# A change to a kernel

A Trainium2 kernel in raw Bass. Each change is traced through the code before it is run; then its result is given, and at the end why.

## The inputs

From the reference program:

~~~python
D_MODEL = 1024
BATCH = 1
SEQ = 256
DEPTH = 2
N_MEM = 256
RMS_EPS = 1e-6
N_SUBNORMS = 6
ML_HEADS = 4
ML_QK_DIM = D_MODEL // 2 // ML_HEADS
ML_V_DIM = D_MODEL // ML_HEADS
ML_CHUNK = 64
ML_GATE_CAP = 15.0
ML_IN_WIDTH = 2 * ML_HEADS * ML_QK_DIM + 2 * D_MODEL + 2 * ML_HEADS
SB_HEADS = 16
SB_HEAD_DIM = D_MODEL // SB_HEADS
SB_BLOCK = 128
XA_HEADS = 4
XA_HEAD_DIM = D_MODEL // XA_HEADS
D_FF = -(-8 * D_MODEL // (3 * 256)) * 256
N_ML_LAYERS = (DEPTH + 1) // 2
N_SB_LAYERS = DEPTH // 2
DEPTH_2 = 1
CHUNK = 64
Q_BLOCK = 128
EPS = 1e-6
HG_HEADS = 4
HG_DK = 128
HG_DV = 128
HG_WIDTH = HG_HEADS * HG_DK
FOX_HEADS = 8
FOX_DH = 64
FOX_WIDTH = FOX_HEADS * FOX_DH
MEM_HEADS = 4
MEM_DH = 128
MEM_WIDTH = MEM_HEADS * MEM_DH
N_BRANCH = 3
D_FF_2 = 2816
CONV_W = 3
IN_SPLITS = (HG_WIDTH, HG_WIDTH, HG_WIDTH, HG_WIDTH,
             FOX_WIDTH, FOX_WIDTH, FOX_WIDTH, FOX_HEADS,
             MEM_WIDTH, N_BRANCH * D_MODEL)
_drawn_inputs = setup_inputs
def setup_inputs(seed=0):
    out = dict(first_inputs(seed))
    for name, value in second_inputs(seed + 1).items():
        if name != "x":
            out[name + "_2"] = value
    return out
def setup_inputs(seed=0):
    import zlib
    import numpy as np
    out = dict(_drawn_inputs(seed))
    spreads = {}
    factors = {'ml_head_gain': 2.983,
     'mem_2': 2.677,
     'norm_mix_g_2': 8.0,
     'norm_mem_g_2': 8.0,
     'hgrn_lb_logits_2': 8.0,
     'hgrn_norm_g_2': 8.0,
     'fox_f_bias_2': 8.0,
     'fox_q_norm_g_2': 8.0,
     'fox_k_norm_g_2': 8.0,
     'mem_q_norm_g_2': 8.0,
     'mem_k_norm_g_2': 8.0,
     'norm_ffn_g_2': 8.0,
     'ffn_conv_b_2': 27.442}
    for name, (base, spread) in spreads.items():
        noise = np.random.default_rng([zlib.crc32(name.encode()), seed]).standard_normal(out[name].shape)
        drawn = base * np.exp(spread * noise) if base else spread * noise
        out[name] = __import__('jax').numpy.asarray(drawn.astype(out[name].dtype))
    for name, factor in factors.items():
        out[name] = (out[name] * factor).astype(out[name].dtype)
    return out
~~~

## The kernel

This version passes the check below. Parts that the changes do not touch are left out, as marked.

~~~python
from contextlib import ExitStack
import concourse.bass as bass
from concourse import mybir
ALU = mybir.AluOpType
ACT = mybir.ActivationFunctionType
AX = mybir.AxisListType
F32 = mybir.dt.float32
BF16 = mybir.dt.bfloat16
F32R = mybir.dt.float32r
U8 = mybir.dt.uint8
EPS = 1e-6
BIG = -1.0e30
D = 1024
NT = 2
FF = 2816
FT = FF // 128
NJ = FT // 2
NRAW = 3
NSP = 4
NAMES = """
# ... lines 21 to 32 stand in the diff
        1), ("am0", 1)),
        "ml_act": (("mlq1", 1), ("ml_ig", 1), ("ml_fg", 1), ("ml_lf", 1), ("mlk1", 1), ("ml_em", 1), ("lb_exp", 1)),
        "ml_dve": (("mlq0", 1), ("ml_b15", 1), ("ml_a", 1), ("ml_d", 1), ("ml_ng", 1), ("mlk0", 1), ("ml_acol", 1),
        ("lb_e", 1)),
        "m2_act": (("mk_act", 1), ("mv_act", 1), ("h_ln", 1), ("hi_act", 1), ("fq_act", 1), ("fk_act", 1), ("f_ln",
        1), ("h_A01", 1), ("fv_act", 1), ("mq_act", 1)),
        "m2_dve": (("mk_dve", 1), ("mv_dve", 1), ("h_k", 1), ("h_G", 1), ("hi_dve", 1), ("fq_dve", 1), ("fk_dve", 1),
        ("f_u", 1), ("f_min", 1), ("f_c", 1), ("f_ng", 1), ("fv_dve", 1), ("f_gq", 1), ("f_cc", 1), ("mq_dve", 1)),
# ... lines 41 to 45 left out
class Piece:
    def __init__(self, n, of, raw, hi, lo):
        self.n, self.of, self.raw, self.hi, self.lo = n, of, raw, hi, lo
class Chunk:
    def __init__(self, n, src, view, pieces, tm_no, cut):
        self.n, self.src, self.view, self.pieces, self.tm_no, self.cut = n, src, view, pieces, tm_no, cut
        self.end = pieces[-1].n + 1
class Rows:
    def __init__(self, h, l, sem, need):
        self.h, self.l, self.sem, self.need, self.met = h, l, sem, need, 0
# ... lines 56 to 60 left out
def build_program(nc, I, out):
    ctx = ExitStack()
    with ctx:
        def sb(name, shape, dt=F32):
            return ctx.enter_context(nc.sbuf_tensor(name, shape, dt))
        ps = ctx.enter_context(nc.psum_tensor("ps", [128, 8, 512], F32))
        raw = sb("raw", [128, NRAW, 2048])
# ... lines 68 to 123 left out
        pieces = []
        def chunk(name, src, cut):
            n = len(order)
            cols, kt = src.shape[1], src.shape[0] // 128
            view = raw[:, n % NRAW, 0:kt * cols].rearrange("p (k c) -> p k c", c=cols)
# ... lines 129 to 220 left out
        S = {}
        for name in NAMES.split():
            S[name] = ctx.enter_context(nc.semaphore(name))
        before = {}
# ... lines 225 to 242 left out
        q3 = reg(0, 1024).rearrange("p (h t) -> p h t", h=4)
# ... lines 244 to 250 left out
        xq = [reg(512 * i, 512).rearrange("p (k t) -> p k t", k=2) for i in range(3)]
# ... lines 252 to 269 left out
        hi = reg(6656, 1024).rearrange("p (t d) -> p t d", t=2)
# ... lines 271 to 284 left out
        mg = reg(8704, 2048).rearrange("p (t d) -> p t d", t=2)
        bt = reg(10752, 1024)
        def sig(i, t):
            return grow[:, i, 512 * t:512 * t + 512] if i < 4 else xn[:, t, 512 * (i - 4):512 * (i - 4) + 512]
        def late(x, L):
            return x.rearrange("p (b h l) -> p b h l", h=2, l=L)[:, :, 1, :]
        def early(x, L):
            return x.rearrange("p (b h l) -> p b h l", h=2, l=L)[:, :, 0, :]
        def half_bank(k, banks):
            return banks[k // 4 * 2 + k % 2], k % 4 // 2
        def tensor_program(pe):
# ... lines 296 to 302 stand in the diff
                            X.met = k + 1
                        pe.matmul(o, p.hi[:, k, :], X.h[:, k, :], start=k == 0, stop=False)
                        pe.matmul(o, p.hi[:, k, :], X.l[:, k, :], start=False, stop=False)
                        m = pe.matmul(o, p.lo[:, k, :], X.h[:, k, :], start=False, stop=k == 7)
                    m.then_inc(S["w_used"], 1)
            def wide(p, X, bank):
                pe.wait_ge(S["w_lo"], p.n + 1)
                for k in range(8):
                    if X.met <= k:
                        pe.wait_ge(X.sem, X.need[k])
                        X.met = k + 1
                    for part in ("hi", "lo") if k == 0 else ("lo", "hi"):
                        if part == "hi":
                            m = pe.matmul(two(ps[:, bank, :]), p.hi[:, k, :], XT2[:, k, :, :], start=k == 0, stop=k == 7)
                        else:
                            pe.matmul(ps[:, bank, 0:256], p.lo[:, k, :], X.h[:, k, :], start=False, stop=False)
                m.then_inc(S["w_used"], 1)
            def tm(name, X, k0, K, banks, second=None):
                for t in range(NT):
                    if t and second:
                        pe.wait_ge(*at(*second))
                    tm_tile(name, X, k0, K, banks[t], t)
            def tm_tile(name, X, k0, K, bank, t):
                o = ps[:, bank, :]
                r = slice(128 * t, 128 * t + 128)
                for i, p in enumerate(C[name].pieces):
                    if not t:
                        pe.wait_ge(S["w_lo"], p.n + 1)
                    for k in range(2):
                        g = k0 + 2 * i + k
                        if X.met <= g:
                            pe.wait_ge(X.sem, X.need[g])
                            X.met = g + 1
                        pe.matmul(o, X.h[:, g, r], p.hi[:, k, :], start=g == 0, stop=False)
                        pe.matmul(o, X.h[:, g, r], p.lo[:, k, :], start=False, stop=False)
                        m = pe.matmul(o, X.l[:, g, r], p.hi[:, k, :], start=False, stop=g == K - 1)
                    if t:
                        m.then_inc(S["w_used"], 1)
                if not t:
                    m.then_inc(S["tm_first"], 1)
            def gate_rows(name, X, bank, m, n):
                p, = C[name].pieces
                pe.wait_ge(S["w_lo"], p.n + 1)
                for j in range(n):
                    o, c = ps[0:m, bank, 256 * j:256 * j + 256], slice(m * j, m * j + m)
                    for k in range(8):
                        pe.matmul(o, p.hi[:, k, c], X.h[:, k, :], start=k == 0, stop=False)
                        pe.matmul(o, p.hi[:, k, c], X.l[:, k, :], start=False, stop=False)
                        t = pe.matmul(o, p.lo[:, k, c], X.h[:, k, :], start=False, stop=k == 7)
                t.then_inc(S["w_used"], 1)
            def turn(src, nk, sem, need, banks, done, own=False):
                for t in range(NT):
                    pe.wait_ge(*at(sem, need[t]))
# ... lines 356 to 372 left out
            def scores(l, h, q, k, nk):
# ... lines 374 to 378 left out
                m.then_inc(S["xs"], 1)
            def weights(l, h):
                pe.wait_ge(S["xp"], 4 * l + h + 1)
                if h:
                    pe.wait_ge(S["xt"], 4 * l + h)
# ... lines 384 to 387 left out
                s.then_inc(S["xw"], 1)
            def outputs(l, h, v, nk):
                pe.wait_ge(S["xt"], 4 * l + h + 1)
                if h:
                    pe.wait_ge(S["xo"], 4 * l + h)
# ... lines 393 to 397 left out
                s.then_inc(S["xv"], 1)
            def cross_attention(l, X, between):
                O = Rows(XTh, XTl, S["xo"], [4 * l + k // 2 + 1 for k in range(8)])
                for i in range(7):
                    if i < 4:
                        if i == 0:
                            pe.wait_ge(X.sem, X.need[2])
                        fm(f"xq{l}_{i}", X, i)
                    if 1 <= i < 5:
# ... lines 407 to 410 left out
                        else:
                            pe.wait_ge(S["xe"], 4 * l + h - 1)
                        pe.wait_ge(S["xq"], 4 * l + h + 1)
                        scores(l, h, xq[h % 3], Kx[:, 2 * h:2 * h + 2, :], 2)
                    if 2 <= i < 6:
                        if i == 2:
                            pe.wait_ge(S["V_dve"], 2 * l + 2)
                            if l:
                                pe.wait_ge(S["m_lo"], 16)
# ... lines 420 to 426 left out
                    if i in (4, 5):
                        out_chunk(f"xo{l}_", i - 4, O)
                out_chunk(f"xo{l}_", 2, O)
                out_chunk(f"xo{l}_", 3, O)
            def feed_forward(f, X):
                def down(j):
# ... lines 433 to 436 left out
                    pp = C[f"d{f}_{j}"].pieces
                    for i, t in ([(0, 0), (1, 0), (0, 1), (1, 1)] if last else [(0, 0), (0, 1), (1, 0), (1, 1)]):
                        p = pp[i]
                        if not t:
                            pe.wait_ge(S["w_lo"], p.n + 1)
                        r = slice(128 * t, 128 * t + 128)
                        for half in range(2):
                            o, c = ps[:, 2 * t + half, :], slice(512 * half, 512 * half + 512)
                            pe.matmul(o, h[:, i, r], p.hi[:, 0, c], start=j == 0 and i == 0, stop=False)
                            pe.matmul(o, h[:, i, r], p.lo[:, 0, c], start=False, stop=False)
                            m = pe.matmul(o, h[:, 2 + i, r], p.hi[:, 0, c], start=False, stop=last and i == 1)
                        if t:
                            m.then_inc(S["w_used"], 1)
                        elif last and i == 1:
                            m.then_inc(S["f_first"], 1)
                for j in range(NJ):
                    if j >= 1:
                        pe.wait_ge(S["f_gate"], NJ * f + j)
                    for i, p in enumerate(C[f"g{f}_{j}"].pieces):
# ... lines 456 to 458 left out
                    elif f == 0:
                        pe.wait_ge(S["K_dve"], 4)
                    elif f == 1:
                        pe.wait_ge(*at("mk_dve", 1))
                        pe.wait_ge(*at("mk_act", 1))
                    for i, p in enumerate(C[f"u{f}_{j}"].pieces):
                        wide(p, X, 6 + i)
                    if j >= 2:
                        down(j - 2)
                down(NJ - 2)
                down(NJ - 1)
            pe.wait_ge(S["g1_in"], 16)
# ... lines 471 to 478 stand in the diff
            pe.wait_ge(*at("mlq0", 1))
            fm("mlk1", X, 0)
            pe.wait_ge(*at("mlq1", 1))
            tm("mlv0a", X, 0, 8, (1, 2), ("ml_fg", 1))
            tm("mlv0b", X, 4, 8, (1, 2))
            pe.wait_ge(*at("ml_a", 1))
            pe.wait_ge(*at("ml_d", 1))
# ... lines 486 to 488 left out
            m.then_inc(S["ml_cols"], 1)
# ... lines 490 to 492 left out
            for h in (1, 2, 3, 0):
# ... lines 494 to 502 left out
                pe.matmul(ps[:, b, 256:384], sel, ng[:, 128:256], start=False, stop=True,
                          skip_group_check=True).then_inc(S["ml_log"], 1)
            pe.wait_ge(*at("mlk1", 1))
            tm_tile("mlv1a", X, 0, 8, 0, 1)
            pe.wait_ge(S["ml_dec"], 4)
# ... lines 508 to 513 left out
            pe.wait_ge(S["m_lo"], 4)
            for h in range(4):
                b = 4 + h
                pe.matmul(ps[:, b, 0:256], k3[:, h, 0:128], q3[:, h, :], start=True, stop=True)
                pe.matmul(ps[:, b, 256:384], k3[:, h, 128:256], q3[:, h, 128:256], start=True, stop=True).then_inc(S["ml_qk"], 1)
            pe.wait_ge(S["mlv_act"], 1)
            tm("mlo0a", X, 0, 8, (1, 2), ("mlv_dve", 1))
            pe.wait_ge(S["ml_p"], 4)
            mem_rows(0, 1)
            tm("mlo0b", X, 4, 8, (1, 2))
            pe.wait_ge(S["mlv_act"], 2)
            tm("mlo1a", X, 0, 8, (3, 0), ("mlv_dve", 2))
            tm("mlo1b", X, 4, 8, (3, 0))
            M = Rows(memTh, memTl, S["m_lo"], [k + 1 for k in range(8)])
            pe.wait_ge(S["m_lo"], 8)
            pe.wait_ge(*at("v_ones", 1))
            for h in range(4):
                pe.matmul(ps[:, 4 + h, 0:257], DP[:, h, 0:128], V4[:, 0, h, 0:257], start=True, stop=True).then_inc(S["ml_num"], 1)
            pe.wait_ge(S["ml_og"], 4)
            keys(0, 0, 0, M)
            pe.wait_ge(S["ml_hs"], 1)
            for h in range(4):
                pe.matmul(ps[:, 4 + h, 0:257], DP[:, h, 128:256], V4[:, 0, h, 0:257], start=True, stop=False)
                pe.matmul(ps[:, 4 + h, 0:257], DP[:, h, 256:384], V4[:, 1, h, 0:257], start=False, stop=True).then_inc(S["ml_num"], 1)
# ... lines 538 to 540 left out
            pe.wait_ge(S["ml_hs"], 2)
# ... lines 542 to 547 left out
            pe.wait_ge(S["z_lo"], 3)
# ... lines 549 to 559 left out
            pe.wait_ge(S["xe"], 4)
# ... lines 561 to 574 left out
            def sb_scores(p):
# ... lines 576 to 583 left out
                m.then_inc(S["sb_z"], 1)
            def sb_weights(p):
                pe.wait_ge(S["sb_sp"], p + 1)
# ... lines 587 to 592 left out
                m.then_inc(S["sb_w"], 1)
            def sb_values(p):
                c = 256 * (p % 2)
                pe.wait_ge(S["sb_a"], p + 1)
# ... lines 597 to 603 left out
                m.then_inc(S["sb_v"], 1)
            for i in range(10):
                if i == 0:
                    pe.wait_ge(X.sem, X.need[2])
# ... lines 608 to 617 left out
                if i == 2:
                    pe.wait_ge(S["sb_k"], 2)
                    fm("sbq2", X, 0)
                if i == 3:
                    pe.wait_ge(S["sbv_dve"], 1)
                    fm("sbk2", X, 1)
                    pe.wait_ge(S["sbv_act"], 1)
                    fm("sbq3", X, 2)
                if i == 4:
                    pe.wait_ge(S["sb_q"], 3)
                    tm("sbv1a", X, 0, 8, (0, 1), ("sb_k", 3))
                    tm("sbv1b", X, 4, 8, (0, 1))
                if i == 5:
                    pe.wait_ge(S["sb_q"], 4)
                    fm("sbk3", X, 2)
                if i == 6:
                    pe.wait_ge(S["sbv_act"], 2)
                    keys(1, 3, 1, M)
                if i == 7:
                    pe.wait_ge(S["sbv_dve"], 2)
                    out_chunk("sbo", 0, sb_O, ("sb_k", 4))
                if i < 8:
                    if i >= 2:
                        pe.wait_ge(S["sb_a"], i - 1)
                    if i % 2 == 0:
                        pe.wait_ge(S["sb_q"], i // 2 + 1)
                        pe.wait_ge(S["sb_k"], i // 2 + 1)
# ... lines 645 to 650 left out
                if i >= 2:
                    p = i - 2
                    if p % 4 == 0:
                        pe.wait_ge(S["sbv_dve"], p // 4 + 1)
                        pe.wait_ge(S["sbv_act"], p // 4 + 1)
                    if p >= 2 and p % 2 == 0:
                        pe.wait_ge(S["sb_lo"], p // 2)
                    sb_values(p)
            pe.wait_ge(S["sb_lo"], 4)
# ... lines 660 to 668 left out
            def mem2_half(part):
# ... lines 670 to 673 left out
                else:
                    pe.wait_ge(S["m_lo"], 12)
# ... lines 676 to 692 left out
            def level(j, i):
                n = 128 if i == 7 else 64
                b0 = 4 + 2 * (j % 2)
                if i == 7:
                    pe.wait_ge(*at("h_k", 1))
                    pe.wait_ge(S["h_q"], 2)
                    pair = [(k8[:, g, :], q8[:, g, :]) for g in range(8)]
                else:
# ... lines 701 to 708 left out
                    pair = [(g, late(g, 1 << i)) for g in g8]
# ... lines 710 to 768 left out
            pe.wait_ge(S["ya_lo"], 4)
# ... lines 770 to 824 left out
            pe.wait_ge(S["yb_lo"], 1)
# ... lines 826 to 841 left out
            pe.wait_ge(S["yb_lo"], 2)
# ... lines 843 to 846 left out
            for i in range(7):
# ... lines 848 to 860 left out
                if 1 <= i < 5:
# ... lines 862 to 867 left out
                    if h >= 2:
                        pe.wait_ge(S["xe"], 8 + h - 1)
# ... lines 870 to 874 left out
            pe.wait_ge(S["mg0"], 1)
            tm("br10a", Yb, 0, 4, (2, 3), ("mg0", 2))
            pe.wait_ge(S["mg0"], 3)
            tm("br20a", Yc, 0, 4, (0, 1), ("mg0", 4))
            pe.wait_ge(S["mt"], 1)
            tm("br11a", Yb, 0, 4, (2, 3), ("mt", 2))
            turn(mg[:, :, 0:512], 4, "mg", (3, 4), (4, 5, 6, 7), "mT_T", own=True)
            pe.wait_ge(S["mt"], 3)
            tm("br21a", Yc, 0, 4, (0, 1), ("mt", 4))
            Xm = Rows(XTh, XTl, S["mT_lo"], [k + 1 for k in range(8)])
            pe.wait_ge(S["mt"], 7)
            out_chunk("mo", 0, Xm, ("mt", 5))
            turn(mg[:, :, 512:1024], 4, "mg", (7, 8), (4, 5, 6, 7), "mT_T", own=True)
            pe.wait_ge(S["mt"], 8)
            out_chunk("mo", 1, Xm, ("mt", 6))
            out_chunk("mo", 2, Xm)
            out_chunk("mo", 3, Xm)
            X = norm_rows(7)
            feed_forward(2, X)
        def scalar_program(act):
            made = [0]
            own = [0]
# ... lines 897 to 903 stand in the diff
                    act.activation(p.hi, p.raw, ACT.Copy).then_inc(S["w_hi"], 1)
                    made[0] += 1
            def past(name):
                hi_to(end(name) + NSP)
            def step(i):
                own[0] += 1
                i.then_inc(S["act_step"], 1)
                return own[0]
            def squares(no):
                for t in range(NT):
                    if no == 0:
                        act.wait_ge(S[f"x_in{t}"], 16)
                    else:
                        act.wait_ge(S["resid"], 2 * no - 1 + t)
                    act.activation(xn[:, t, :], xr[:, t, :], ACT.Square, accum_out=n_st[no][t][0]).then_inc(S["n_sq"], 1)
            def mem_squares(i):
                for t in range(NT):
                    act.wait_ge(S[f"mem{i}_in{t}"], 16)
                    act.activation(mem_n[i][:, t, :], mem_tm[:, t, :], ACT.Square, accum_out=m_st[i][t][0]).then_inc(S["m_sq"], 1)
            def norm_hi(no, g):
                for k in range(8):
                    b, half = half_bank(k, (0, 1, 2, 3))
                    act.wait_ge(S["n_T"], 8 * no + k + (1 if half else 3))
                    if half:
                        act.wait_ge(S["n_lo"], 8 * no + k - 1)
                    act.activation(XTh[:, k, :], ps[:, b, 256 * half:256 * half + 256], ACT.Copy,
                                   scale=g[:, k:k + 1]).then_inc(S["n_hi"], 1)
            def mem_hi(i, part, g):
                for k in range(4):
                    b, half = half_bank(k, (6, 7))
                    act.wait_ge(S["m_T"], 8 * i + 4 * part + k + (1 if half else 3))
                    if half:
                        act.wait_ge(S["m_lo"], 8 * i + 4 * part + k - 1)
                    act.activation(memTh[:, 4 * part + k, :], ps[:, b, 256 * half:256 * half + 256], ACT.Copy,
                                   scale=g[:, 4 * part + k:4 * part + k + 1]).then_inc(S["m_hi"], 1)
            def post_squares(i, first, second):
                for t in range(NT):
                    sem, v = (first, second)[t]
                    act.wait_ge(*at(sem, v))
                    act.activation(heads(xn[:, t, :], 2), ps[:, 2 * t:2 * t + 2, :], ACT.Square,
                                   accum_out=pa_st[i][t][0]).then_inc(S["pa_sq"], 1)
            def evac(dst, name, bank, sem, t=1):
                act.wait_ge(*((S["w_used"], end(name)) if t else (S["tm_first"], C[name].tm_no)))
                act.activation(dst, ps[:, bank, :], ACT.Copy).then_inc(S[sem], 1)
            def through(dst, f, name, banks, sem):
                for t in range(NT):
                    act.wait_ge(*((S["w_used"], end(name)) if t else (S["tm_first"], C[name].tm_no)))
                    act.activation(dst(t), ps[:, banks[t], :], f).then_inc(S[sem], 1)
            def exps(l, h, scale):
                act.wait_ge(S["xm"], 4 * l + h + 1)
# ... lines 954 to 957 left out
                e.then_inc(S["xe"], 1)
            def weights(l, h):
                act.wait_ge(S["xw"], 4 * l + h + 1)
                act.activation(PT_of[l][h % 2], two(ps[:, 6, :]), ACT.Copy).then_inc(S["xt"], 1)
            def outputs(l, h, nk, dst):
                act.wait_ge(S["xv"], 4 * l + h + 1)
                act.activation(dst[:, h * nk:h * nk + nk, :].rearrange("p a t -> p (a t)"), ps[:, 7, 0:256 * nk],
                               ACT.Copy).then_inc(S["xo_hi"], 1)
# ... lines 966 to 980 left out
            def feed_forward(f):
# ... lines 982 to 995 left out
                for j in range(NJ):
# ... lines 997 to 1000 left out
                    if j >= 3:
                        act.wait_ge(S["w_used"], end(f"d{f}_{j - 3}"))
# ... lines 1003 to 1019 left out
            act.wait_ge(S["w_used"], end("mlq1"))
            act.activation(q3[:, 2:4, :], two(ps[:, 1, :]), ACT.Copy).then_inc(S["mlq1"], 1)
            past("mlg")
            act.wait_ge(S["w_used"], end("mlg"))
# ... lines 1024 to 1031 left out
            act.wait_ge(S["w_used"], end("mlk1"))
# ... lines 1033 to 1037 left out
            for n, h in enumerate((1, 2, 3, 0)):
                act.wait_ge(S["ml_log"], n + 1)
                act.activation(DP[:, h, 0:256], ps[:, 4 + h, 0:256], ACT.Exp, bias=acol[:, h:h + 1])
                act.activation(DP[:, h, 256:384], ps[:, 4 + h, 256:384], ACT.Exp, bias=acol[:, 8 + h:9 + h]).then_inc(S["ml_dec"], 1)
            act.wait_ge(S["tm_first"], C["mlv0b"].tm_no)
            act.activation(V4[:, 0, 0:2, 0:256], two(ps[:, 1, :]), ACT.Copy).then_inc(S["mlv_act"], 1)
# ... lines 1044 to 1047 left out
            act.wait_ge(S["tm_first"], C["mlv1b"].tm_no)
            act.activation(V4[:, 0, 2:4, 0:256], two(ps[:, 3, :]), ACT.Copy).then_inc(S["mlv_act"], 1)
# ... lines 1050 to 1054 left out
            act.wait_ge(S["m_x"], 2)
# ... lines 1056 to 1058 left out
            for t in range(NT):
                act.wait_ge(S["ml_hs"], t + 1)
# ... lines 1061 to 1068 left out
            act.wait_ge(S["w_used"], end("K0_1"))
# ... lines 1070 to 1073 left out
            for k in range(8):
                b, half = half_bank(k, (0, 1, 2, 3))
                act.wait_ge(S["z_T"], k + (1 if half else 3))
                if half:
                    act.wait_ge(S["z_lo"], k - 1)
                act.activation(XTh[:, k, :], ps[:, b, 256 * half:256 * half + 256], ACT.Copy,
                               scale=g[:, k:k + 1]).then_inc(S["z_hi"], 1)
# ... lines 1081 to 1087 left out
            act.wait_ge(S["w_used"], end("K0_3"))
# ... lines 1089 to 1099 left out
            act.wait_ge(S["w_used"], end("K1_1"))
# ... lines 1101 to 1111 left out
            def sb_q(c):
# ... lines 1113 to 1116 left out
            for i in range(10):
# ... lines 1118 to 1135 left out
                if i == 6:
                    past("K1_3")
                    act.wait_ge(S["w_used"], end("K1_3"))
# ... lines 1139 to 1141 left out
                if i < 8:
                    b, s = 4 + 2 * (i % 2), Sp[i % 3]
                    act.wait_ge(S["sb_z"], i + 1)
                    act.wait_ge(S["act_step"], step(act.activation(s, ps[:, b:b + 2, 0:384], ACT.Abs)))
                    act.wait_ge(S["act_step"], step(act.activation(s, s, ACT.Exp, scale=-1.0)))
                    act.activation(s, s, ACT.Ln, bias=1.0).then_inc(S["sb_ln"], 1)
                if 1 <= i < 9:
                    p = i - 1
                    b = 4 + 2 * (p % 2)
                    act.wait_ge(S["sb_w"], i)
                    act.activation(Aw[p % 2], ps[:, b:b + 2, 0:384], ACT.Exp).then_inc(S["sb_a"], 1)
                if i >= 2 and i % 2:
                    p = i - 2
                    act.wait_ge(S["sb_v"], p + 1)
                    act.activation(Oh2[p // 2], two(ps[:, 3, :]), ACT.Copy).then_inc(S["sb_hi"], 1)
# ... lines 1157 to 1181 left out
            for i in range(2):
                past(f"hq{i}")
                act.wait_ge(S["w_used"], end(f"hq{i}"))
                act.activation(hq[:, 2 * i:2 * i + 2, :], two(ps[:, i, :]), ACT.Silu).then_inc(S["h_q"], 1)
            for i in range(2):
                past(f"hf{i}")
                act.wait_ge(S["w_used"], end(f"hf{i}"))
# ... lines 1189 to 1196 left out
            def head_squares(n, sems):
                src, nh = hn_src[n]
                for t in range(NT):
                    act.wait_ge(*at(sems[t], 1))
                    act.activation(sqa[n][:, 512 * t:512 * t + 512], src[:, t, :], ACT.Square).then_inc(S["hn_sq"], 1)
            def turned(dst, bank, half, sem, need, done, **scale):
                act.wait_ge(*at(sem, need))
# ... lines 1204 to 1234 left out
            for t in range(NT):
                act.wait_ge(S["h_o"], t + 1)
                act.activation(KQ[0][:, 512 * t:512 * t + 512], ps[:, 6 + t, :], ACT.Square).then_inc(S["ho_sq"], 1)
# ... lines 1238 to 1240 left out
            for k in range(4):
                b, half = half_bank(k, (4, 5))
                if half:
                    act.wait_ge(S["ya_lo"], k - 1)
# ... lines 1245 to 1274 left out
            def fox_outputs(g):
                act.wait_ge(S["fx_v"], g + 1)
                act.activation(ybh[:, 2 * g:2 * g + 2, :], two(ps[:, 4, :]), ACT.Copy).then_inc(S["yb_hi"], 1)
# ... lines 1278 to 1318 left out
            for k in range(4):
                turned(XTh[:, k, :], 4 + k, 0, "mT_T", k + 1, "mT_hi")
            past("mo0")
            for k in range(4):
                turned(XTh[:, 4 + k, :], 4 + k, 0, "mT_T", 4 + k + 1, "mT_hi")
            past("mo2")
            for half in range(2):
                c = slice(512 * half, 512 * half + 512)
                for t in range(NT):
                    act.wait_ge(S["mo_add"], 2 * half + t + 1)
                    act.activation(xn[:, t, c], xr[:, t, c], ACT.Square, scale=D ** -0.5,
                                   accum_out=half_sq[t][half]).then_inc(S["half_sq"], 1)
            past("mo3")
            norm_hi(7, gain2(32))
            act.wait_ge(S["gains"], 3)
            feed_forward(2)
        def vector_program(dve):
            made = [0]
            own = [0]
# ... lines 1338 to 1345 stand in the diff
            def step(i):
                own[0] += 1
                i.then_inc(S["dve_step"], 1)
                return own[0]
            def gain_columns(i):
                n, o, b = ((96, 0, 6), (53, 96, 6), (88, 149, 4))[i]
                dve.wait_ge(S["gains_T"], i + 1)
                dve.tensor_copy(gcol[:, o:o + n], ps[:, b, 0:n]).then_inc(S["gains"], 1)
            def normed(no):
                for t in range(NT):
                    dve.wait_ge(S["n_r"], 2 * no + t + 1)
                    dve.tensor_scalar(xn[:, t, :], xr[:, t, :], n_st[no][t][2], None, ALU.mult).then_inc(S["n_x"], 1)
            def mem_normed(i):
                for t in range(NT):
                    dve.wait_ge(S["m_r"], 2 * i + t + 1)
                    dve.tensor_scalar(mem_n[i][:, t, :], mem_tm[:, t, :], m_st[i][t][2], None, ALU.mult).then_inc(S["m_x"], 1)
            def rest(h, l, bank, half, g, sem, need, done):
                dve.wait_ge(*at(sem, need))
                dve.scalar_tensor_tensor(l, ps[:, bank, 256 * half:256 * half + 256], g, h.bitcast(F32), ALU.mult,
                                         ALU.subtract).then_inc(S[done], 1)
            def norm_lo(no, g):
                for k in range(8):
                    b, half = half_bank(k, (0, 1, 2, 3))
                    rest(XTh[:, k, :], XTl[:, k, :], b, half, g[:, k:k + 1], "n_hi", 8 * no + k + 1, "n_lo")
            def mem_lo(i, part, g):
                for k in range(4):
                    b, half = half_bank(k, (6, 7))
                    n = 4 * part + k
                    rest(memTh[:, n, :], memTl[:, n, :], b, half, g[:, n:n + 1], "m_hi", 8 * i + n + 1, "m_lo")
            def post_add(i):
                for t in range(NT):
                    dve.wait_ge(S["pa_sq"], 2 * i + t + 1)
                    dve.wait_ge(S[f"row_in{i}"], 16)
                    dve.tensor_tensor(heads(xn[:, t, :], 2), ps[:, 2 * t:2 * t + 2, :], heads(grow[:, i % 4, :], 2),
                                      ALU.mult).then_inc(S["pa_m"], 1)
                    dve.wait_ge(S["pa_m"], 2 * i + t + 1)
                    dve.wait_ge(S["pa_r"], 2 * i + t + 1)
                    dve.scalar_tensor_tensor(xr[:, t, :], xn[:, t, :], pa_st[i][t][2], xr[:, t, :], ALU.mult,
                                             ALU.add).then_inc(S["resid"], 1)
            def plain_add(first, second):
                for t in range(NT):
                    dve.wait_ge(S[(first, second)[t][0]], (first, second)[t][1])
                    dve.tensor_tensor(heads(xr[:, t, :], 2), heads(xr[:, t, :], 2), ps[:, 2 * t:2 * t + 2, :],
                                      ALU.add).then_inc(S["resid"], 1)
            def pair(dst, name, bank, sem):
                dve.wait_ge(S["w_used"], end(name))
                dve.tensor_copy(dst, two(ps[:, bank, :])).then_inc(S[sem], 1)
            def first_tile(dst, name, bank, sem):
                dve.wait_ge(S["tm_first"], C[name].tm_no)
                dve.tensor_copy(dst, ps[:, bank, :]).then_inc(S[sem], 1)
            def soft(l, h, scale):
                nm, ns, sm, ri = xa_st[l][h]
                P = P_of[l][h % 3]
                dve.wait_ge(S["xs"], 4 * l + h + 1)
                dve.wait_ge(S["dve_step"], step(dve.tensor_reduce(nm, two(ps[:, 4 + h % 2, :]), AX.X, ALU.max, negate=True)))
                dve.tensor_scalar(ns, nm, scale, None, ALU.mult).then_inc(S["xm"], 1)
                dve.wait_ge(S["xe"], 4 * l + h + 1)
                dve.wait_ge(S["dve_step"], step(dve.reciprocal(ri, sm)))
                dve.tensor_tensor(P, P, ri.unsqueeze(2).to_broadcast([128, 2, 256]), ALU.mult).then_inc(S["xp"], 1)
            def outputs(l, h, nk, dh, dl):
                dve.wait_ge(S["xo_hi"], 4 * l + h + 1)
                dve.tensor_tensor(dl[:, h * nk:h * nk + nk, :].rearrange("p a t -> p (a t)"), ps[:, 7, 0:256 * nk],
                                  dh[:, h * nk:h * nk + nk, :].rearrange("p a t -> p (a t)").bitcast(F32),
                                  ALU.subtract).then_inc(S["xo"], 1)
            def cross_attention(l, between):
                for i in range(7):
                    if i < 4:
                        past(f"xq{l}_{i}")
                        pair(xq[i % 3], f"xq{l}_{i}", i, "xq")
# ... lines 1415 to 1420 left out
                    if i in (4, 5):
                        past(f"xo{l}_{i - 4}")
                past(f"xo{l}_2")
            def feed_forward(f):
                for j in range(NJ):
                    e = NJ * f + j + 1
                    past(f"g{f}_{j}")
                    dve.wait_ge(S["w_used"], end(f"g{f}_{j}"))
# ... lines 1429 to 1440 left out
                    dve.wait_ge(S["w_used"], end(f"u{f}_{j}"))
# ... lines 1442 to 1446 left out
                    dve.tensor_tensor(Hr[j % 3][:, 2:4, :].rearrange("p a t -> p (a t)"), f_prod[j % 2],
                                      Hr[j % 3][:, 0:2, :].rearrange("p a t -> p (a t)").bitcast(F32),
                                      ALU.subtract).then_inc(S["f_lo"], 1)
                    if j >= 2:
                        past(f"d{f}_{j - 2}")
                past(f"d{f}_{NJ - 2}")
            gain_columns(0)
            normed(0)
            lo_to(2)
# ... lines 1456 to 1462 stand in the diff
            dve.tensor_scalar(b15[0:4, :], gb[0:4, 0:2], 1.0 / 15.0, None, ALU.mult).then_inc(S["ml_b15"], 1)
            dve.wait_ge(*at("ones", 1))
            dve.wait_ge(*at("ml_lf", 1))
            dve.wait_ge(S["dve_step"], step(dve.tensor_tensor_scan(spc, onesf[0:4, :], fg, 0.0, ALU.mult, ALU.add)))
            dve.scalar_tensor_tensor(av, ig, 15.0, spc, ALU.mult, ALU.add).then_inc(S["ml_a"], 1)
            dve.wait_ge(*at("ml_a", 1))
            dve.wait_ge(S["dve_step"], step(dve.tensor_tensor_scan(mv_, av, av, 0.0, ALU.max, ALU.max)))
            dve.tensor_tensor(dv, spc, mv_, ALU.subtract).then_inc(S["ml_d"], 1)
            dve.tensor_scalar(ng, mv_, -1.0, None, ALU.mult).then_inc(S["ml_ng"], 1)
            past("mlk0")
            pair(k3[:, 0:2, :], "mlk0", 3, "mlk0")
# ... lines 1474 to 1477 left out
            dve.wait_ge(S["ml_cols"], 1)
            dve.tensor_copy(acol, ps[:, 4, 0:16]).then_inc(S["ml_acol"], 1)
            dve.wait_ge(S["w_used"], end("mlv0b"))
            dve.tensor_copy(V4[:, 1, 0:2, 0:256], two(ps[:, 2, :])).then_inc(S["mlv_dve"], 1)
# ... lines 1482 to 1485 left out
            for h in range(4):
                dve.wait_ge(S["ml_qk"], h + 1)
                dve.wait_ge(S["ml_dec"], 4)
                dve.scalar_tensor_tensor(DP[:, h, :], ps[:, 4 + h, 0:384], 128.0 ** -0.5, DP[:, h, :], ALU.mult,
                                         ALU.mult).then_inc(S["ml_p"], 1)
            dve.wait_ge(S["w_used"], end("mlv1b"))
            dve.tensor_copy(V4[:, 1, 2:4, 0:256], two(ps[:, 0, :])).then_inc(S["mlv_dve"], 1)
# ... lines 1493 to 1497 left out
            dve.tensor_tensor(lb_e[:, 0:4], l0, lb_mx, ALU.subtract)
            dve.tensor_tensor(lb_e[:, 4:8], l1, lb_mx, ALU.subtract).then_inc(S["lb_e"], 1)
# ... lines 1500 to 1506 left out
            for t in range(NT):
                dn, rd, dm = den_st[t]
                hs = heads(xn[:, t, :], 4)
                dve.wait_ge(S["ml_num"], 4 * t + 4)
# ... lines 1511 to 1516 left out
                dve.tensor_tensor(hs, ps[:, 4:8, 0:256], rd.unsqueeze(2).to_broadcast([128, 4, 256]),
                                  ALU.mult).then_inc(S["ml_hs"], 1)
                dve.wait_ge(S["h_r"], t + 1)
                dve.wait_ge(S["ml_og"], 4)
# ... lines 1521 to 1523 left out
                z.then_inc(S["ml_z"], 1)
# ... lines 1525 to 1564 left out
            def sb_k(c):
                past(f"sbk{c}")
                pair(kT[:, 2 * c:2 * c + 2, :], f"sbk{c}", (1, 0, 1, 2)[c], "sb_k")
            for i in range(10):
# ... lines 1569 to 1590 left out
                if i < 8:
                    b, s = 4 + 2 * (i % 2), Sp[i % 3]
                    dve.wait_ge(S["sb_ln"], i + 1)
                    dve.scalar_tensor_tensor(s, ps[:, b:b + 2, 0:384], 0.0, s, ALU.max, ALU.add).then_inc(S["sb_sp"], 1)
                if i >= 2 and i % 2:
                    p = (i - 2) // 2
                    dve.wait_ge(S["sb_hi"], p + 1)
                    dve.tensor_tensor(Ol2[p], two(ps[:, 3, :]), Oh2[p].bitcast(F32), ALU.subtract).then_inc(S["sb_lo"], 1)
# ... lines 1599 to 1638 left out
            def decayed(i):
# ... lines 1640 to 1644 left out
                dve.tensor_tensor(kq.rearrange("p (b c) -> p b c", c=2 * L), gr,
                                  gr[:, :, L - 1:L].to_broadcast([128, 512 // L, 2 * L]), ALU.subtract).then_inc(S["h_d"], 1)
# ... lines 1647 to 1662 left out
            def head_sums(n):
                src, nh = hn_src[n]
                for t in range(NT):
                    dve.wait_ge(S["hn_sq"], 2 * n + t + 1)
                    dve.tensor_reduce(hn_st[n][t][0], heads(sqa[n][:, 512 * t:512 * t + 512], nh), AX.X,
                                      ALU.add).then_inc(S["hn_ss"], 1)
            def head_scaled(n, done):
                src, nh = hn_src[n]
                for t in range(NT):
                    dve.wait_ge(S["hn_r"], 2 * n + t + 1)
# ... lines 1673 to 1675 left out
            def turned(dst, bank, g, sem, done):
                for k in (0, 2):
                    dve.wait_ge(*at(sem, 3))
# ... lines 1679 to 1704 left out
            dve.tensor_tensor(kq7[:, :, 0, :], G4[:, :, 0, :], G4[:, :, 0, 127:128].to_broadcast([128, 4, 128]),
                              ALU.subtract).then_inc(S["h_d"], 1)
# ... lines 1707 to 1712 left out
            dve.wait_ge(S["w_used"], end("ff"))
# ... lines 1714 to 1718 left out
            dve.wait_ge(S["dve_step"], step(dve.scalar_tensor_tensor(fl, fl, 0.0, fc, ALU.min, ALU.subtract)))
# ... lines 1720 to 1724 left out
            for t in range(NT):
                dve.wait_ge(S["ho_sq"], t + 1)
                dve.tensor_reduce(ho_st[t][0], heads(KQ[0][:, 512 * t:512 * t + 512], 4), AX.X, ALU.add).then_inc(S["ho_ss"], 1)
            head_sums(1)
            for t in range(NT):
                o = KQ[0][:, 512 * t:512 * t + 512]
                dve.wait_ge(S["ho_r"], t + 1)
# ... lines 1732 to 1755 left out
            def fox_max(g):
# ... lines 1757 to 1759 left out
                for t in range(NT):
# ... lines 1761 to 1763 left out
                    dve.tensor_tensor(m, fcol, m, ALU.subtract).then_inc(S["fx_m"], 1)
# ... lines 1765 to 1776 left out
            def fox_outputs(g):
                dve.wait_ge(S["yb_hi"], g + 1)
                dve.tensor_tensor(ybl[:, 2 * g:2 * g + 2, :], two(ps[:, 4, :]), ybh[:, 2 * g:2 * g + 2, :].bitcast(F32),
                                  ALU.subtract).then_inc(S["yb_lo"], 1)
# ... lines 1781 to 1797 left out
            def branch(name, i, banks, dst, sem):
                for t in range(NT):
                    dve.wait_ge(*((S["w_used"], end(name)) if t else (S["tm_first"], C[name].tm_no)))
                    dve.wait_ge(S["gate"], 2 * i + t + 1)
                    dve.tensor_tensor(dst(t), ps[:, banks[t], :], sig(i, t), ALU.mult).then_inc(S[sem], 1)
            def first_branch(half, banks):
                branch(f"br0{half}a", half, banks, lambda t: mg[:, t, 512 * half:512 * half + 512], "mg0")
            def next_branch(name, i, banks, n):
                for t in range(NT):
                    dve.wait_ge(*((S["w_used"], end(name)) if t else (S["tm_first"], C[name].tm_no)))
                    dve.wait_ge(S["gate"], 2 * i + t + 1)
                    if n:
                        dve.wait_ge(S["mg"], 2 * n - 1 + t)
                    dve.tensor_tensor(bt[:, 512 * t:512 * t + 512], ps[:, banks[t], :], sig(i, t), ALU.mult).then_inc(S["mt"], 1)
# ... lines 1812 to 1833 left out
            for k in range(4):
                rest(XTh[:, 4 + k, :], XTl[:, 4 + k, :], 4 + k, 0, 1.0, "mT_hi", 4 + k + 1, "mT_lo")
            past("mo2")
            for half, name in enumerate(("mo2", "mo3")):
                c = slice(512 * half, 512 * half + 512)
                for t in range(NT):
                    dve.wait_ge(*((S["w_used"], end(name)) if t else (S["tm_first"], C[name].tm_no)))
                    dve.tensor_tensor(xr[:, t, c], xr[:, t, c], ps[:, 2 * t + half, :], ALU.add).then_inc(S["mo_add"], 1)
# ... lines 1842 to 1845 left out
            plain_add(("f_first", 3), ("w_used", end(f"d2_{NJ - 1}")))
        def gpsimd_program(pool):
            own = [0]
            def step(i):
                own[0] += 1
                i.then_inc(S["pool_step"], 1)
                return own[0]
            def rstd(stat3, n, cnt, sem, need, done):
                ss, m, r = stat3
                pool.wait_ge(*at(sem, need))
                pool.wait_ge(S["pool_step"], step(pool.tensor_scalar(m, ss, 1.0 / cnt, EPS, ALU.mult, ALU.add)))
                pool.tensor_tensor(r, m, mhalf[:, 0:n], ALU.pow).then_inc(S[done], 1)
            def norm(no):
                for t in range(NT):
                    rstd(n_st[no][t], 1, D, "n_sq", 2 * no + t + 1, "n_r")
            def mem_norm(i):
                for t in range(NT):
                    rstd(m_st[i][t], 1, D, "m_sq", 2 * i + t + 1, "m_r")
            def post_norm(i):
                for t in range(NT):
                    rstd(pa_st[i][t], 1, D, "pa_sq", 2 * i + t + 1, "pa_r")
# ... lines 1867 to 1869 left out
            def head_norm(n):
                nh = hn_src[n][1]
                for t in range(NT):
                    rstd(hn_st[n][t], nh, 512 // nh, "hn_ss", 2 * n + t + 1, "hn_r")
            pool.memset(ident[:, :], 0.0)
            z = step(pool.memset(identb[:, :], 0.0))
            pool.memset(mhalf[:, :], -0.5).then_inc(S["mhalf"], 1)
            pool.wait_ge(S["pool_step"], z)
            pool.affine_select(ident[:, :], ident[:, :], [[-1, 128]], ALU.not_equal, 1.0, base=0,
# ... lines 1879 to 1884 stand in the diff
                pool.wait_ge(S["pool_step"], step(pool.memset(m[:, :], 0.0)))
                pool.affine_select(m[:, :], m[:, :], [[st_, 128]], ALU.is_ge, BIG, base=base,
                                   channel_multiplier=cm).then_inc(S["masks"], 1)
            z = step(pool.memset(triN[:, :], -1.0))
            pool.memset(onesf[:, :], 1.0).then_inc(S["ones"], 1)
            pool.memset(onesN[:, :], -1.0).then_inc(S["ones"], 1)
            pool.wait_ge(S["pool_step"], z)
            pool.affine_select(triN[:, :], triN[:, :], [[-1, 128]], ALU.is_ge, 0.0, base=0,
# ... lines 1893 to 1895 left out
            pool.wait_ge(S["pool_step"], z)
            for i in range(7):
                L = 1 << i
                v = late(lf[:, i, :], L)
                pool.wait_ge(S["pool_step"], step(pool.memset(v, 1.0)))
                pool.wait_ge(S["pool_step"], step(pool.affine_select(
# ... lines 1902 to 1904 left out
            pool.wait_ge(S["pool_step"], z)
# ... lines 1906 to 1928 left out
            pool.wait_ge(S["pa_m"], 2)
# ... lines 1930 to 1932 left out
            pool.wait_ge(S["pa_m"], 4)
# ... lines 1934 to 1938 left out
            pool.wait_ge(S["m_x"], 2)
# ... lines 1940 to 1947 left out
            pool.wait_ge(S["w_used"], end("hq0"))
# ... lines 1949 to 1958 left out
            for t in range(NT):
                rstd(ho_st[t], 4, 128, "ho_ss", t + 1, "ho_r")
# ... lines 1961 to 1963 left out
            for n, half in enumerate((0, 0, 1, 1)):
                for t in range(NT):
                    dst = mg[:, t, 512 * half:512 * half + 512]
                    pool.wait_ge(S["mt"], 2 * n + t + 1)
                    pool.wait_ge(S["mg0"], 2 * half + t + 1)
                    if n:
                        pool.wait_ge(S["mg"], 2 * n + t - 1)
                    pool.tensor_tensor(dst, dst, bt[:, 512 * t:512 * t + 512], ALU.add).then_inc(S["mg"], 1)
            for t in range(NT):
                ss, m, r = n_st[7][t]
                pool.wait_ge(S["half_sq"], 3 + t)
                pool.wait_ge(S["pool_step"], step(pool.tensor_scalar(m, half_sq[t][0], half_sq[t][1], EPS, ALU.add, ALU.add)))
                pool.tensor_tensor(r, m, mhalf[:, 0:1], ALU.pow).then_inc(S["n_r"], 1)
        def sync_program(sp):
            for t in range(NT):
                sp.dma_start(xr[:, t, :], x2[:, t, :]).then_inc(S[f"x_in{t}"], 16)
# ... lines 1980 to 1986 stand in the diff
            for t in range(NT):
                sp.wait_ge(S["resid"], 13 + t)
                sp.dma_start(o2[:, t, :], xr[:, t, :]).then_inc(S["out"], 16)
            sp.wait_ge(S["out"], 32)
        block = ctx.enter_context(nc.Block())
        @block.sync
        def _(e):
            sync_program(e)
# ... lines 1995 to 2025 left out
~~~

## The check

Each version is built for the chip and then run in the instruction-level simulator with its race detector on. The run must end, and the outputs must be finite and agree with the reference within bounds. A version can fail by a data race, a semaphore race, a deadlock, NaN or inf, wrong values, a read of memory that it has not written, or a refusal by the build. The simulator fills memory that was never written with NaN and refuses most reads of bytes that still belong to an earlier tile.

## Change 1, to the kernel above

~~~diff
--- before.py
+++ after.py
@@ -21,12 +21,12 @@
 K_act K_dve V_act V_dve act_step constants dve_step f_act f_cols f_conv f_first f_gate f_hi f_lo f_prod
 f_tap2 f_up fb_in fx_e fx_m fx_p fx_pa fx_pd fx_s fx_t fx_v g1_in g2_in g3_in gains gains_T gate gb_in h_A
 h_A01m h_cp h_d h_e h_f h_m1 h_m2 h_n h_o h_q h_r h_sq h_z half_sq heads_T heads_a heads_d heads_n hg_act
-hn_r hn_sq hn_ss ho_r ho_sq ho_ss m2_act m2_dve mT_T mT_hi mT_lo m_T m_hi m_lo m_r m_sq m_x mem0_in0 mem0_in1
-mem1_in0 mem1_in1 mg mg0 ml_act ml_cols ml_dec ml_dve ml_hs ml_log ml_num ml_og ml_p ml_qk ml_z mlv_act
-mlv_dve mo_add mt n_T n_hi n_lo n_r n_sq n_x out pa_m pa_r pa_sq pool_step resid row_in0 row_in1 row_in2
-row_in3 row_in4 row_in5 sb_a sb_hi sb_k sb_ln sb_lo sb_q sb_sp sb_v sb_w sb_z sbv_act sbv_dve tm_first w_hi
-w_lo w_raw0 w_raw1 w_raw2 w_used x_in0 x_in1 xe xm xo xo_hi xp xq xs xt xv xw ya_hi ya_lo yb_hi yb_lo z_T
-z_hi z_lo
+hn_r hn_sq hn_ss ho_r ho_sq ho_ss lo_first m2_act m2_dve mT_T mT_hi mT_lo m_T m_hi m_lo m_r m_sq m_x mem0_in0
+mem0_in1 mem1_in0 mem1_in1 mg mg0 ml_act ml_cols ml_dec ml_dve ml_hs ml_log ml_num ml_og ml_p ml_qk ml_z
+mlv_act mlv_dve mo_add mt n_T n_hi n_lo n_r n_sq n_x out pa_m pa_r pa_sq pool_step resid row_in0 row_in1
+row_in2 row_in3 row_in4 row_in5 sb_a sb_hi sb_k sb_ln sb_lo sb_q sb_sp sb_v sb_w sb_z sbv_act sbv_dve
+tm_first w_first w_hi w_lo w_raw0 w_raw1 w_raw2 w_used x_in0 x_in1 xe xm xo xo_hi xp xq xs xt xv xw ya_hi
+ya_lo yb_hi yb_lo z_T z_hi z_lo
 """
 SHARED = {
         "constants": (("mhalf", 1), ("ident", 1), ("identb", 1), ("masks", 3), ("ones", 3), ("levels", 1), ("v_ones",
@@ -296,7 +296,10 @@
             def fm(name, X, bank):
                 for i, p in enumerate(C[name].pieces):
                     o = ps[:, bank, 256 * i:256 * i + 256]
-                    pe.wait_ge(S["w_lo"], p.n + 1)
+                    if p.n == 1:
+                        pe.wait_ge(S["lo_first"], 1)
+                    else:
+                        pe.wait_ge(S["w_lo"], p.n + 1)
                     for k in range(8):
                         if X.met <= k:
                             pe.wait_ge(X.sem, X.need[k])
@@ -471,8 +474,8 @@
             pe.wait_ge(*at("ident", 1))
             pe.transpose(ps[:, 6, 0:96], grows[0:96, 0, :], ident[0:96, 0:96]).then_inc(S["gains_T"], 1)
             X = norm_rows(0)
-            pe.wait_ge(S["n_lo"], 3)
-            fm("mlq0", X, 0)
+            pe.wait_ge(S["n_lo"], 2)
+            fm("mlq0", X, 4)
             fm("mlq1", X, 1)
             gate_rows("mlg", X, 2, 4, 2)
             fm("mlk0", X, 3)
@@ -897,7 +900,9 @@
             def hi_to(n):
                 while made[0] < min(n, len(pieces)):
                     p = pieces[made[0]]
-                    if p.n == 0 or pieces[p.n - 1].of != p.of:
+                    if p.n == 0:
+                        act.wait_ge(S["w_first"], 16)
+                    elif p.n == 1 or pieces[p.n - 1].of != p.of:
                         act.wait_ge(S[f"w_raw{p.of % NRAW}"], 16 * (p.of // NRAW + 1))
                     if p.n >= NSP:
                         act.wait_ge(S["w_used"], p.n - NSP + 1)
@@ -1338,8 +1343,11 @@
             def lo_to(n):
                 while made[0] < min(n, len(pieces)):
                     p = pieces[made[0]]
-                    dve.wait_ge(S["w_hi"], p.n + 1)
-                    dve.tensor_tensor(p.lo, p.raw, p.hi.bitcast(F32), ALU.subtract).then_inc(S["w_lo"], 1)
+                    if p.n == 2:
+                        dve.wait_ge(S["lo_first"], 1)
+                    if p.n != 1:
+                        dve.wait_ge(S["w_hi"], p.n + 1)
+                        dve.tensor_tensor(p.lo, p.raw, p.hi.bitcast(F32), ALU.subtract).then_inc(S["w_lo"], 2 if p.n == 2 else 1)
                     made[0] += 1
             def past(name):
                 lo_to(end(name) + NSP)
@@ -1456,7 +1464,7 @@
             norm_lo(0, gain1(0, 0))
             lo_to(4)
             past("mlq0")
-            pair(q3[:, 0:2, :], "mlq0", 0, "mlq0")
+            pair(q3[:, 0:2, :], "mlq0", 4, "mlq0")
             past("mlq1")
             past("mlg")
             dve.wait_ge(S["gb_in"], 32)
@@ -1879,6 +1887,9 @@
                                channel_multiplier=1).then_inc(S["ident"], 1)
             pool.wait_ge(*at("mhalf", 1))
             norm(0)
+            second = pieces[1]
+            pool.wait_ge(S["w_hi"], 2)
+            pool.tensor_tensor(second.lo, second.raw, second.hi.bitcast(F32), ALU.subtract).then_inc(S["lo_first"], 1)
             pool.affine_select(identb[:, :], identb[:, :], [[-1, 128]], ALU.not_equal, 1.0, base=0,
                                channel_multiplier=1).then_inc(S["identb"], 1)
             for m, cm, st_, base in ((mInc, -1, 1, 0), (mStr, -1, 1, -1), (mRow, 1, -1, 0)):
@@ -1980,7 +1991,12 @@
             for c in order:
                 if c.n >= NRAW:
                     sp.wait_ge(S["w_lo"], order[c.n - NRAW].end)
-                sp.dma_start(c.view, c.src.rearrange("(k p) c -> p k c", p=128)).then_inc(S[f"w_raw{c.n % NRAW}"], 16)
+                src, sem = c.src.rearrange("(k p) c -> p k c", p=128), S[f"w_raw{c.n % NRAW}"]
+                if c.n == 0:
+                    sp.dma_start(c.pieces[0].raw, src[:, :, 0:128]).then_inc(S["w_first"], 16)
+                    sp.dma_start(c.pieces[1].raw, src[:, :, 128:256]).then_inc(sem, 16)
+                    continue
+                sp.dma_start(c.view, src).then_inc(sem, 16)
                 if c is C["mlg"]:
                     for t in range(NT):
                         sp.dma_start(mem_tm[:, t, :], m1[:, t, :]).then_inc(S[f"mem0_in{t}"], 16)
~~~

### Trace

1. The hunks, in order.
 - `NAMES` gains `lo_first` and `w_first`.
 - PE `fm` waits on `lo_first` for piece 1 instead of `w_lo`.
 - PE start: `n_lo` wait 3 becomes 2, and mlq0 goes to bank 4 instead of 0.
 - ACT `hi_to`: piece 0 waits `w_first`, piece 1 waits `w_raw0`.
 - DVE `lo_to`: piece 1 is skipped; piece 2 waits `lo_first` and adds 2 to `w_lo`.
 - DVE `pair` for mlq0 reads bank 4.
 - Pool, after `norm(0)`, makes the low part of piece 1.
 - SP splits the DMA of chunk 0 in two.

2. Names. Counting the printed names gives 147 before and 149 after. The Trainium skill's overview gives 256 semaphores per NeuronCore; some of them are reserved, and the two extra names likely fit in the rest.

3. Chunk 0 layout. mlq0 is the first matrix PE uses, and `fm` puts piece i at columns `256 * i` of one bank, so it has two pieces of 128 columns over k = 0..7. A slot holds 2048 words, that is 8 × 256. The new DMAs move `src[:, :, 0:128]` and `src[:, :, 128:256]`, both [128, 8, 128], into the matching piece views. Does `continue` drop anything? The rest of the loop body is `sp.dma_start(c.view, src)`, which the two new DMAs replace, and the `mlg` branch, which ends the hunk, and chunk 0 is not mlg. Nothing is lost.

4. ACT and raw data. Piece 0 waits `w_first` ≥ 16, fed by its own DMA alone. Piece 1 takes the `elif p.n == 1` branch: `w_raw0` ≥ 16 × (0 // 3 + 1) = 16, fed by the second DMA alone. Piece 2 has a different `of`, so it waits `w_raw1` ≥ 16. Chunk 3 later raises `w_raw0` from 16 to 32, and its pieces wait 32. Can chunk 3's increment mix with the 16? Its DMA first waits `w_lo` ≥ `order[0].end` = 2, which lies behind ACT's read of piece 1. The counts stay separate.

5. `w_lo` by hand. Piece 0: DVE waits `w_hi` ≥ 1, and the count goes 0 to 1. Piece 1: only `made` advances. Piece 2: DVE waits `lo_first` ≥ 1 and `w_hi` ≥ 3, and the count goes 1 to 3. Piece 3 makes 4, and piece n thereafter n + 1. Consumers of pieces 2 and later wait `p.n + 1`, so they see the old numbers. Chunk 3's wait for 2 is met at 3, after DVE has seen Pool finish; Pool's read of raw slot 0 is therefore ordered before the overwrite. One engine alone increments `w_lo`, so no second source can meet the wait. Is an increment of 2 legal? The Trainium skill's overview says compute semaphores go by 1, in contrast to DMA's 16; no printed line shows a larger compute step either way. This stays a small risk of refusal, not a shown fault.

6. Pool's new instruction. `pool.wait_ge(S["w_hi"], 2)` sits behind ACT's conversion of piece 1, which itself sits behind the DMA, so raw and hi are both written. All operands are SBUF pieces that DVE handled before, and the Trainium skill's GPSIMD page lists `TENSOR_TENSOR` on that engine; PSUM is not touched. The subtraction is of fp32 views, the same arithmetic. Each core works its own partitions, and no input comes from a preceding Pool instruction, so the page's warning on consecutive Pool instructions does not bite. The following `affine_select` touches `identb` only.

7. Reuse of split slot 1. Piece 5 shares it (NSP = 4). ACT waits `w_used` ≥ 2 before writing hi. PE raises that to 2 only after using piece 1, for which it waited `lo_first`. Pool's read of hi and write of lo are thus before ACT's write, and DVE's write of lo for piece 5 follows `w_hi` ≥ 6 and its own `lo_first` wait. Closed through two paths.

8. Deadlock question: could Pool stall before producing something ACT needs in order to reach `w_hi` = 2? Pool has already done `norm(0)`, which supplies `n_r`, and `ident` and `mhalf` come earlier. The delayed items are `identb`, masks and the rest. ACT's body around piece 1 is left out, but before the change DVE's `lo_to(2)` stood ahead of `norm_lo` and needed `w_hi` = 2, so ACT reaches it without any `n_lo`. ACT's printed waits for pieces 0 and 1 are DMA only. DVE waits `lo_first` in `lo_to(4)`, after `norm_lo`, when Pool's two inputs need nothing more from DVE. No cycle appears.

9. PE's start wait. The transposes of `norm_rows(0)` fill banks 0 to 3: k = 0 and 2 in bank 0, k = 1 and 3 in bank 1. The old value 3 freed bank 0 before mlq0. Bank 4 needs no such wait, as `n_lo` consumers read banks 0 to 3 and the printed gains transpose uses bank 6. Does mlq1 still find bank 1 clear, since k = 3 is drained only at `n_lo` = 4? `fm` for mlq0 runs k = 0..7 with `X.wait` on `X.need[k]`.

10. Correction to that wording: the lines are `if X.met <= k: pe.wait_ge(X.sem, X.need[k])`. Rows for norm 0 is left out, but a product of `X.l[:, 7, :]` in mlq0 requires the eighth low row, so `n_lo` = 8 is passed before mlq1. Banks 1, 2, 3 and, for mlk1, bank 0 are then drained.

11. Bank 4 afterwards. DVE's `pair(..., "mlq0", 4, "mlq0")` waits `w_used` ≥ `end("mlq0")` = 2 and copies 512 columns. The next printed PE use of bank 4 is the `ml_cols` group, read by `dve.tensor_copy(acol, ps[:, 4, 0:16])`; PE passes `pe.wait_ge(*at("mlq0", 1))` before mlk1, well ahead. `gain_columns` index 2 also uses bank 4, but no third gains transpose appears among the printed PE lines up to mlv0b. Within mlq0, piece 1's `start` clears the bank's bits after piece 0's group has finished, so no sum is lost.

12. Weighing. Counters, slot reuse, DMA split and bank move all hold. The riskiest new access is Pool's read of raw and hi with its write of lo: `w_hi` ≥ 2 closes the inputs, `lo_first` closes PE's read, and DVE's wait before the +2 closes the raw slot. What remains is the acceptance of a compute increment of 2. The forecast is that the version passes.

Verdict before the run: it passes the check (chance of passing: 84 in 100).

### Result

The version passed the check. It also gave the right result on a Trainium2 chip.

## Why change 1 passed

A near version failed with a data race:

~~~text
PsumBankConflict: PSUM bank conflict (core 0): PE WRITE(ps) and the earlier Activation READ(ps) both use PSUM bank 0, partitions 0-31, and nothing orders them: the earlier instruction is Activation instruction #11 and engine PE is only synchronized with Activation instructions through #10.
Prior Instruction I-495 : ACT Activation wait:S[n_lo]>=1 out=[dt.float32r@RR_set+512:[[11264, 128], [1, 256]]] in=[dt.float32@ps_set+256:[[4096, 128], [1, 256]], 0, dt.float32@gcol_set+2:[[240, 128], [1, 1]], 0] func=ActivationFunctionType.Copy  update:S[n_hi]++1
[cut]
~~~

From that version to this one:

~~~diff
--- before.py
+++ after.py
@@ -476,5 +476,5 @@
             X = norm_rows(0)
             pe.wait_ge(S["n_lo"], 2)
-            fm("mlq0", X, 0)
+            fm("mlq0", X, 4)
             fm("mlq1", X, 1)
             gate_rows("mlg", X, 2, 4, 2)
@@ -1465,5 +1465,5 @@
             lo_to(4)
             past("mlq0")
-            pair(q3[:, 0:2, :], "mlq0", 0, "mlq0")
+            pair(q3[:, 0:2, :], "mlq0", 4, "mlq0")
             past("mlq1")
             past("mlg")
~~~

The easiest place to break is the first write of `fm("mlq0", X, 4)` behind `pe.wait_ge(S["n_lo"], 2)`. By `half_bank`, norm 0 keeps k = 0 and k = 2 in bank 0. A count of 2 shows that DVE finished k = 0 and 1, so ACT finished those two; ACT's k = 2 read of bank 0 may still be running. The old wait for 3 covered it.

The near version kept the 2 but wrote mlq0 to bank 0. Its message names that pair: a PE write and I-495, an ACT read at `ps_set+256` that waits `S[n_lo]>=1`, which is `k - 1` for k = 2; PE was ordered only through ACT instruction #10. The two differing lines are the PE bank and the bank that DVE's `pair` reads.

The deciding rule, in the message and on the Trainium skill's PSUM page, is that two engines may not touch one bank × quadrant unordered, even at different columns. Norm 0 never uses bank 4. Later matrices reuse banks 1, 2, 3 and 0 only after mlq0's own waits on `X.need[k]`, and `pe.wait_ge(*at("mlq0", 1))` before mlk1 covers DVE's read of bank 4.

The trace in hindsight. The forecast was right. Step 9 decided it: the old 3 freed bank 0, and bank 4 needs no such wait; step 10 carried the order on to banks 1, 2, 3 and 0. The 147 and 149 names, the `w_lo` counts 1 and 3, and the `w_used` count 2 recount correctly. Step 9's "`X.wait` on `X.need[k]`" is false wording; the line is `pe.wait_ge(X.sem, X.need[k])`, as step 10 corrected. Steps 3 and 4 rested on the left-out order of chunks, step 8 on left-out ACT lines, step 10 on left-out `norm_rows`, and step 11 on left-out PE lines. The result settles the doubt over an increment of 2 on `w_lo`: the build, the simulator and the chip run all accepted it.

To carry over. When a wait before a PSUM write is lowered, list which half-banks the remaining count proves drained by every reading engine, and check that both halves of the written bank are among them or that those readers do not use the bank at all.
